# Reordering of the opening phase: small-vector loads, adaLN weight buffers, context token loads, and the head-0 context gather with its decay preparation

A Trainium2 kernel in Tile, reviewed for correctness before it was run.

## The reference

~~~python
import jax, jax.numpy as jnp
from jax import lax
import numpy as np
D_MODEL = 1024
BATCH = 1
SEQ = 512
DEPTH = 1
GRID_W = 64
CTX_LEN = 256
N_HEADS = 4
D_KEY = D_MODEL // 2
D_VAL = D_MODEL
HEAD_K = D_KEY // N_HEADS
HEAD_V = D_VAL // N_HEADS
DECAY_RANK = 16
DECAY_TAU = 16.0
CHUNK = 64
D_CONV = D_MODEL
CONV_W = 3
D_FF = ((-(-8 * D_MODEL // 3)) + 255) // 256 * 256
EPS = 1e-6
IN_SPLITS = (D_KEY, D_KEY, D_VAL, D_VAL, 2 * DECAY_RANK, D_CONV, D_CONV, D_CONV, D_MODEL, D_MODEL)
N_IN = sum(IN_SPLITS)
kernel_name = "hybrid_gla_shortconv_dit_block"
def rmsnorm(x, g):
    xf = x.astype(jnp.float32)
    y = xf * lax.rsqrt(jnp.mean(xf * xf, axis=-1, keepdims=True) + EPS)
    return (y * g.astype(jnp.float32)).astype(x.dtype)
def modulate(h, shift, scale):
    return h * (1.0 + scale[:, None, :]) + shift[:, None, :]
def gla_chunked(q, k, v, log_a, s0):
    Bn, H, T, K = q.shape
    V = v.shape[-1]
    N = T // CHUNK
    f = lambda t: t.astype(jnp.float32).reshape(Bn, H, N, CHUNK, t.shape[-1])
    q, k, v, log_a = f(q), f(k), f(v), f(log_a)
    q = q * (K ** -0.5)
    b = jnp.cumsum(log_a, axis=3)
    b_mid = b[:, :, :, CHUNK // 2 - 1:CHUNK // 2, :]
    b_last = b[:, :, :, CHUNK - 1:, :]
    causal = jnp.tril(jnp.ones((CHUNK, CHUNK), dtype=bool))
    scores = jnp.einsum('bhnik,bhnjk->bhnij', q * jnp.exp(b - b_mid), k * jnp.exp(b_mid - b))
    scores = jnp.where(causal, scores, 0.0)
    o_intra = jnp.einsum('bhnij,bhnjv->bhniv', scores, v)
    kv = jnp.einsum('bhnjk,bhnjv->nbhkv', k * jnp.exp(b_last - b), v)
    decay = jnp.moveaxis(jnp.exp(b_last[:, :, :, 0, :]), 2, 0)
    def step(s, inp):
        d, kv_n = inp
        return d[..., None] * s + kv_n, s
    s_final, s_before = lax.scan(step, s0.astype(jnp.float32), (decay, kv))
    o_inter = jnp.einsum('bhnik,nbhkv->bhniv', q * jnp.exp(b), s_before)
    return (o_intra + o_inter).reshape(Bn, H, T, V), s_final
def gla_bidir(q, k, v, la_f, la_b, s0_f, s0_b):
    o_f, s_f = gla_chunked(q, k, v, la_f, s0_f)
    flip = lambda t: jnp.flip(t, axis=2)
    o_b, s_b = gla_chunked(flip(q), flip(k), flip(v), flip(la_b), s0_b)
    return o_f + flip(o_b), s_f, s_b
def project(h, w_in, w_dec_up, b_dec):
    Bn, T, _ = h.shape
    z = h @ w_in
    q, k, v, g, dd, cb, cc, ch, ga, gb = jnp.split(z, np.cumsum(IN_SPLITS)[:-1].tolist(), axis=-1)
    dd = dd.reshape(Bn, T, 2, DECAY_RANK)
    zd = jnp.einsum('btdr,drk->dbtk', dd, w_dec_up) + b_dec[:, None, None, :]
    log_a = jax.nn.log_sigmoid(zd.astype(jnp.float32)) / DECAY_TAU
    heads = lambda t, hd: t.reshape(Bn, T, N_HEADS, hd).transpose(0, 2, 1, 3)
    return (heads(q, HEAD_K), heads(k, HEAD_K), heads(v, HEAD_V), g,
            heads(log_a[0], HEAD_K), heads(log_a[1], HEAD_K), cb, cc, ch, ga, gb)
def seq_conv(u, w):
    pad = CONV_W // 2
    T = u.shape[1]
    up = jnp.pad(u, ((0, 0), (pad, pad), (0, 0)))
    y = up[:, 0:T] * w[0]
    for j in range(1, CONV_W):
        y = y + up[:, j:j + T] * w[j]
    return y
def merge_branches(o, g, cb, cc, ch, ga, gb, rows, g_head, w_gla_out, w_conv, w_conv_out, w_mix_out):
    Bn, H, T, V = o.shape
    o = rmsnorm(o, g_head).transpose(0, 2, 1, 3).reshape(Bn, T, H * V).astype(g.dtype)
    y_gla = (o * jax.nn.silu(g)) @ w_gla_out
    u = cc * ch
    if rows is None:
        uc = seq_conv(u, w_conv)
    else:
        uc = seq_conv(u.reshape(Bn * rows, T // rows, -1), w_conv).reshape(Bn, T, -1)
    y_conv = (cb * uc) @ w_conv_out
    merged = jax.nn.sigmoid(ga) * y_gla + jax.nn.sigmoid(gb) * y_conv
    return merged @ w_mix_out
def swiglu(h, w_in, w_out):
    a, b = jnp.split(h @ w_in, 2, axis=-1)
    return (jax.nn.silu(a) * b) @ w_out
def setup_inputs(seed: int = 0) -> dict:
    key = jax.random.key(seed)
    ks = jax.random.split(key, 20)
    nrm = lambda k, shape, s: jax.random.normal(k, shape, jnp.float32) * s
    return {
        "x": nrm(ks[0], (BATCH, SEQ, D_MODEL), 1.0),
        "c": nrm(ks[1], (BATCH, D_MODEL), 1.0),
        "ctx": nrm(ks[2], (BATCH, CTX_LEN, D_MODEL), 1.0),
        "c_ctx": nrm(ks[3], (D_MODEL,), 1.0),
        "w_ada": nrm(ks[4], (DEPTH, D_MODEL, 6 * D_MODEL), 0.5 * D_MODEL ** -0.5),
        "b_ada": nrm(ks[5], (DEPTH, 6 * D_MODEL), 0.01),
        "g_mix": 1.0 + nrm(ks[6], (DEPTH, D_MODEL), 0.02),
        "w_in": nrm(ks[7], (DEPTH, D_MODEL, N_IN), D_MODEL ** -0.5),
        "w_dec_up": nrm(ks[8], (DEPTH, 2, DECAY_RANK, D_KEY), DECAY_RANK ** -0.5),
        "b_dec": nrm(ks[9], (DEPTH, 2, D_KEY), 0.1),
        "g_head": 1.0 + nrm(ks[10], (DEPTH, HEAD_V), 0.02),
        "w_gla_out": nrm(ks[11], (DEPTH, D_VAL, D_MODEL), D_VAL ** -0.5),
        "w_conv": nrm(ks[12], (DEPTH, CONV_W, D_CONV), CONV_W ** -0.5),
        "w_conv_out": nrm(ks[13], (DEPTH, D_CONV, D_MODEL), D_CONV ** -0.5),
        "w_mix_out": nrm(ks[14], (DEPTH, D_MODEL, D_MODEL), D_MODEL ** -0.5),
        "g_ffn": 1.0 + nrm(ks[15], (DEPTH, D_MODEL), 0.02),
        "w_ffn_in": nrm(ks[16], (DEPTH, D_MODEL, 2 * D_FF), D_MODEL ** -0.5),
        "w_ffn_out": nrm(ks[17], (DEPTH, D_FF, D_MODEL), D_FF ** -0.5),
        "g_final": 1.0 + nrm(ks[18], (D_MODEL,), 0.02),
    }
def reference(x, c, ctx, c_ctx, w_ada, b_ada, g_mix, w_in, w_dec_up, b_dec, g_head, w_gla_out,
              w_conv, w_conv_out, w_mix_out, g_ffn, w_ffn_in, w_ffn_out, g_final):
    rows = x.shape[1] // GRID_W
    bc = ctx.shape[0]
    zeros_state = jnp.zeros((bc, N_HEADS, HEAD_K, HEAD_V), jnp.float32)
    for l in range(DEPTH):
        last = l == DEPTH - 1
        mod_lat = jnp.split(jax.nn.silu(c) @ w_ada[l] + b_ada[l], 6, axis=-1)
        mod_ctx = jnp.split(jax.nn.silu(c_ctx)[None, :] @ w_ada[l] + b_ada[l], 6, axis=-1)
        sh1, sc1, gt1, sh2, sc2, gt2 = mod_lat
        sh1c, sc1c, gt1c, sh2c, sc2c, gt2c = mod_ctx
        pl = project(modulate(rmsnorm(x, g_mix[l]), sh1, sc1), w_in[l], w_dec_up[l], b_dec[l])
        pc = project(modulate(rmsnorm(ctx, g_mix[l]), sh1c, sc1c), w_in[l], w_dec_up[l], b_dec[l])
        o_c, s_cf, s_cb = gla_bidir(pc[0], pc[1], pc[2], pc[4], pc[5], zeros_state, zeros_state)
        o_l, _, _ = gla_bidir(pl[0], pl[1], pl[2], pl[4], pl[5], s_cf, s_cb)
        mix_l = merge_branches(o_l, pl[3], pl[6], pl[7], pl[8], pl[9], pl[10], rows, g_head[l],
                               w_gla_out[l], w_conv[l], w_conv_out[l], w_mix_out[l])
        x = x + gt1[:, None, :] * mix_l
        if not last:
            mix_c = merge_branches(o_c, pc[3], pc[6], pc[7], pc[8], pc[9], pc[10], None, g_head[l],
                                   w_gla_out[l], w_conv[l], w_conv_out[l], w_mix_out[l])
            ctx = ctx + gt1c[:, None, :] * mix_c
        x = x + gt2[:, None, :] * swiglu(modulate(rmsnorm(x, g_ffn[l]), sh2, sc2), w_ffn_in[l], w_ffn_out[l])
        if not last:
            ctx = ctx + gt2c[:, None, :] * swiglu(modulate(rmsnorm(ctx, g_ffn[l]), sh2c, sc2c),
                                                  w_ffn_in[l], w_ffn_out[l])
    return rmsnorm(x, g_final)
_drawn_inputs = setup_inputs
def setup_inputs(seed=0):
    import zlib
    import numpy as np
    out = dict(_drawn_inputs(seed))
    spreads = {}
    factors = {'ctx': 14.554,
     'c_ctx': 22.611,
     'b_ada': 4.45,
     'g_mix': 6.622,
     'w_dec_up': 3.214,
     'b_dec': 64.0,
     'g_head': 176.717,
     'g_ffn': 64.0,
     'g_final': 23.818}
    for name, (base, spread) in spreads.items():
        noise = np.random.default_rng([zlib.crc32(name.encode()), seed]).standard_normal(out[name].shape)
        drawn = base * np.exp(spread * noise) if base else spread * noise
        out[name] = __import__('jax').numpy.asarray(drawn.astype(out[name].dtype))
    for name, factor in factors.items():
        out[name] = (out[name] * factor).astype(out[name].dtype)
    return out
~~~

## The kernel before

This version passed the check below.

Parts that the change does not touch are left out, as marked.

~~~python
from contextlib import ExitStack
import concourse.bass as bass
import concourse.tile as tile
from concourse import mybir
from concourse._compat import with_exitstack
from concourse.masks import make_identity
F32 = mybir.dt.float32
F32R = mybir.dt.float32r
BF16 = mybir.dt.bfloat16
U8 = mybir.dt.uint8
AF = mybir.ActivationFunctionType
ALU = mybir.AluOpType
PSUM = bass.MemoryType.PSUM
P = 128
D = 1024
KT = D // P
T = 512
TC = 256
NT = T // P
NC_ = TC // P
H = 4
HV = 256
CH = 64
DFF = 2816
FT = DFF // P
EPS = 1e-6
INV_TAU = 1.0 / 16.0
QSCALE = 128.0 ** -0.5
ORDER0 = "17 B 3 B 4 B 6 B 9 B 1 F0 5 B 1 kt0 1 A 4 F1 kv0 4 kt1 1 A 1 A 2 kv1 3 A 3 o 8 A 13 ot"
ORDER = "10 B 1 B 2 B 6 B 9 B 4 B F0 17 kt0 F1 A 2 kv0 2 kt1 11 kv1 A A 1 A A 2 o 33 ot"
ORDER3 = "3 B 4 B 3 B 12 B 4 B B 9 F1 F0 11 kt0 5 kv0 2 kt1 11 kv1 13 o 10 ot"
CQ, CK, CV, CG, CD = 0, 512, 1024, 2048, 3072
CCB, CCC, CCH, CGA, CGB = 3104, 4128, 5152, 6176, 7200
R_GM, R_GF, R_BA, R_GH, R_BD, R_WC, R_N = 0, 8, 16, 64, 66, 74, 98
@with_exitstack
def hybrid_block(ctx: ExitStack, tc: tile.TileContext, x, c, ctxt, c_ctx, w_ada, b_ada, g_mix, w_in,
                 w_dec_up, b_dec, g_head, w_gla_out, w_conv, w_conv_out, w_mix_out, g_ffn,
                 w_ffn_in, w_ffn_out, g_final, out):
    nc = tc.nc
# ... lines 40 to 42 left out
    cst = ctx.enter_context(tc.tile_pool(name="cst", bufs=1))
    wp = ctx.enter_context(tc.tile_pool(name="wp", bufs=3))
    up = ctx.enter_context(tc.tile_pool(name="up", bufs=1))
    sm = ctx.enter_context(tc.tile_pool(name="sm", bufs=4))
    ps = ctx.enter_context(tc.tile_pool(name="ps", bufs=8, space=PSUM))
    NU = 10
    NX = 29
    G3 = 4
    def u2(name, dt=F32, shape=(P, 512)):
        return up.tile(list(shape), dt, tag="u2", name=name, bufs=NU)
    def uv(name, dt=F32, shape=(P, 512)):
        return up.tile(list(shape), dt, tag="uv", name=name, bufs=6)
    def hbig(name):
        t = [up.tile([P, 4, T], F32R, tag="hb", name=f"{name}{i}", bufs=4) for i in range(4)]
        return t[:2], t[2:]
    def uh(name, dt=F32, shape=(P, 512)):
        return up.tile(list(shape), dt, tag="uh", name=name, bufs=8)
    def uo(name, dt=F32, shape=(P, 512)):
        return up.tile(list(shape), dt, tag="uo", name=name, bufs=8)
    def ux(name, dt=F32, shape=(P, 512)):
        return ep.tile(list(shape), dt, tag="ux", name=name, bufs=NX)
    def bank(name, shape=(P, 512)):
        return ps.tile(list(shape), F32, tag="ps", name=name, bufs=3)
    def gbank(name, shape=(P, 512)):
        return ps.tile(list(shape), F32, tag="pg", name=name, bufs=5)
# ... lines 68 to 77 left out
    def f32(ap):
        return ap.bitcast(F32)
    def split(src, hi, lo):
        act_.copy(hi, src)
        dve.tensor_sub(lo, src, f32(hi))
    def raw_unit(src, name):
        a, b = src.shape[0] // P, src.shape[1]
        r = wp.tile([P, a, b], F32, tag="raw", name=f"r_{name}", bufs=4)
        nc.sync.dma_start(r, src.rearrange("(a p) b -> p a b", p=P))
        return r
    def split_raw(r, name):
        shp = list(r.shape)
        hi = wp.tile(shp, F32R, tag="whi", name=f"h_{name}", bufs=4)
        lo = wp.tile(shp, F32R, tag="wlo", name=f"l_{name}", bufs=4)
        split(r, hi, lo)
        return hi, lo
    class Slab:
        def __init__(self, w, c0, n, name, k0=0, k1=KT):
            per = 1024 // n
            self.u = []
            for k in range(k0, k1, per):
                e = min(k + per, k1)
                hl = split_raw(raw_unit(w[k * P:e * P, c0:c0 + n], f"{name}_{k}"), f"{name}_{k}")
                self.u += [(hl, i) for i in range(e - k)]
            self.k0 = k0
        def at(self, k, cs):
            (hi, lo), i = self.u[k - self.k0]
            return hi[:, i, cs], lo[:, i, cs]
    def pe_pin(ins):
        if pinned[0]:
            tc.keep_in_program_order(ins)
    def mm(*a, **k):
        pe_pin(nc.tensor.matmul(*a, **k))
    def tr(*a):
        pe_pin(nc.tensor.transpose(*a))
    def mm3(o, a, b, start, stop):
        mm(o, a[0], b[0], start=start, stop=False)
        mm(o, a[0], b[1], start=False, stop=False)
        mm(o, a[1], b[0], start=False, stop=stop)
    def rstd_of(ss, n, width, name):
        r = sm.tile([P, n], F32, tag=f"rs{n}", name=f"rs_{name}")
        act_.activation(r, ss, AF.Sqrt, bias=eps, scale=1.0 / width)
        dve.reciprocal(r, r)
        return r
    c_rows = cst.tile([16, P], F32, name="c_rows")
    nc.sync.dma_start(c_rows[0:8, :], c.rearrange("o (r f) -> (o r) f", f=P))
    nc.sync.dma_start(c_rows[8:16, :], c_ctx.rearrange("(r f) -> r f", f=P))
    ident = cst.tile([P, P], F32, name="ident")
    make_identity(nc, ident)
    vrow = u2("vrow")
    vec = cst.tile([P, R_N], F32, name="vec")
    def small_vectors():
        for r0, src in ((R_GM, g_mix), (R_GF, g_ffn), (R_BA, b_ada), (R_GH, g_head)):
            n = src.shape[1] // P
            nc.sync.dma_start(vrow[r0:r0 + n, :P], src.rearrange("o (r f) -> (o r) f", f=P))
        nc.sync.dma_start(vrow[R_BD:R_BD + 8, :P], b_dec[0].rearrange("d (r f) -> (d r) f", f=P))
        nc.sync.dma_start(vrow[R_WC:R_WC + 24, :P], w_conv[0].rearrange("d (r f) -> (d r) f", f=P))
    eps = cst.tile([P, 1], F32, name="eps")
    nc.vector.memset(eps, EPS)
    ones = cst.tile([P, P], F32R, name="ones")
    smask = cst.tile([P, TC + T], BF16, name="smask")
    nc.vector.memset(smask, 1.0)
    nc.vector.memset(smask.rearrange("p (n c) -> p n c", c=CH)[:, :, 0:1], 0.0)
    zeros = cst.tile([P, T], BF16, name="zeros")
    nc.vector.memset(zeros, 0.0)
    masks = []
    for d in range(2):
        m = u2(f"m{d}")
        if d == 0:
            nc.vector.memset(m[:, P:2 * P], 1.0)
            nc.vector.tensor_copy(ones, m[:, P:2 * P])
        s = 1 if d == 0 else -1
        nc.gpsimd.memset(m, 1.0)
        nc.gpsimd.affine_select(out=m[:, :P], in_=m[:, :P], compare_op=ALU.is_ge, fill=0.0, base=0,
                                pattern=[[s, P]], channel_multiplier=-s)
        mk = cst.tile([P, NT, P], U8, name=f"mask{d}")
        for s_ in range(NT):
            nc.vector.tensor_copy(mk[:, s_, :], m[:, :P])
        masks.append(mk)
    TP = []
    for d in range(2):
        t = cst.tile([P, NT, P], F32, name=f"TP{d}")
        nc.vector.memset(t, 0.0)
        TP.append(t)
    cps = bank("cps")
    nc.tensor.transpose(cps[:, :16], c_rows, ident[:16, :16])
    c2 = cst.tile([P, 16], F32, name="c2")
    nc.scalar.activation(c2, cps[:, :16], AF.Silu)
    root = sm.tile([P, 1], F32, tag="ss", name="root")
    nc.scalar.activation(root, c2[:, 0:1], AF.Sqrt, bias=eps, scale=0.0)
    c2v = c2.rearrange("p (s k) -> p k s", s=2)
    hp = tc.alloc_tile_pool(name="hp", bufs=1)
    cw = u2("cw", F32, (P, KT, 32))
    nc.vector.memset(cw, 0.0)
    nc.vector.tensor_copy(cw[:, :, 0:2], c2v)
    sel = hp.tile([P, 2, 2], F32, name="sel")
    for s_ in range(2):
        nc.vector.tensor_add(sel[:, s_, :], ident[:, 32 * s_:32 * s_ + 2], ident[:, 64 + 32 * s_:66 + 32 * s_])
    xsT = hp.tile([P, KT, T], F32, name="xsT")
    def token_load(i):
        if i < NT:
            xt = hp.tile([P, D], F32, tag="xt", name=f"xt{i}", bufs=4)
            nc.sync.dma_start(xt, x[i * P:(i + 1) * P, :])
        else:
            xt = wp.tile([P, D], F32, tag="raw", name=f"xt{i}", bufs=4)
            nc.sync.dma_start(xt, ctxt[(i - NT) * P:(i - NT + 1) * P, :])
        return xt
    def normed(i, xt):
        junk = u2(f"junk{i}", BF16, (P, D))
        ss = sm.tile([P, 1], F32, tag="ss", name=f"ss{i}")
        act_.activation(junk, xt, AF.Square, accum_out=ss)
        dve.tensor_scalar_mul(xt, xt, rstd_of(ss, 1, D, f"x{i}"))
    def turn(i, xt, dst, j):
        for hh_ in range(2):
            tp = gbank(f"xtp{i}_{hh_}", (P, 4, P))
            for k in range(4):
                tr(tp[:, k, :], xt[:, (hh_ * 4 + k) * P:(hh_ * 4 + k + 1) * P], ident)
            (act_.copy if hh_ == 0 else dve.tensor_copy)(dst[hh_][:, :, j * P:(j + 1) * P], tp)
    modT = cst.tile([P, KT, 2, 2], F32, name="modT")
    gs = cst.tile([P, KT, 2], F32, name="gs")
    def ada_load(hf):
        us = []
        for k in range(KT):
            src = w_ada[k * P:(k + 1) * P, :2 * D].rearrange("p (s f) -> p s f", s=2)[:, :, hf * 512:(hf + 1) * 512]
            if hf == 0:
                ts = [(uo if s_ else uh)(f"wa{k}{s_}") for s_ in range(2)]
                for s_ in range(2):
                    nc.sync.dma_start(ts[s_], src[:, s_, :])
            else:
                if k % 2 == 0:
                    t = wp.tile([P, 2, 512], F32, tag="raw", name=f"wa1{k}", bufs=4)
                else:
                    t = hp.tile([P, 2, 512], F32, tag="wa", name=f"wa1{k}", bufs=4)
                nc.sync.dma_start(t, src)
                ts = [t[:, s_, :] for s_ in range(2)]
            us.append(ts)
        return us
    def ada_rows(hf, us):
        rows = gbank(f"ada{hf}")
        for k in range(KT):
            for s_ in range(2):
                g_ = 64 * (k % 2) + 32 * s_
                mm(rows[g_:g_ + 32, :], cw[:, k, :], us[k][s_], start=k < 2, stop=k >= KT - 2)
        rsb = u2(f"adar{hf}")
        dve.tensor_copy(rsb, rows)
        return rsb
    hhi, hlo = hbig("h")
    h = [(hhi[k // 4][:, k % 4, :], hlo[k // 4][:, k % 4, :]) for k in range(KT)]
    hc = []
    def mod_split(src, f, j, hi, lo):
        g_, sh = gs[:, f, j:j + 1], modT[:, f, 0, j:j + 1]
        act_.activation(hi, src, AF.Identity, scale=g_, bias=sh)
        dve.tensor_scalar(src, src, g_, sh, ALU.mult, ALU.add)
        dve.tensor_sub(lo, src, f32(hi))
    def mod_cols(hf, rsb):
        cp = gbank(f"adac{hf}")
        for i in range(4):
            mm(cp[:, 4 * i:4 * i + 4], rsb[:, i * P:(i + 1) * P], sel.rearrange("p s c -> p (s c)"), start=True, stop=True)
        fs = slice(4 * hf, 4 * hf + 4)
        ba = vec[:, R_BA:R_BA + 2 * KT].rearrange("p (s f) -> p f s", s=2)
        dve.tensor_tensor(modT[:, fs], cp[:, 0:16].rearrange("p (f s c) -> p f s c", f=4, s=2),
                          ba[:, fs, :].unsqueeze(3).broadcast_to([P, 4, 2, 2]), ALU.add)
        dve.scalar_tensor_tensor(gs[:, fs, :], modT[:, fs, 1, :], 1.0,
                                 vec[:, R_GM + 4 * hf:R_GM + 4 * hf + 4].unsqueeze(2).broadcast_to([P, 4, 2]), ALU.add, ALU.mult)
    def modulate(f):
        mod_split(xsT[:, f, :], f, 0, *h[f])
    def wdu_load():
        wraw = u2("wraw")
        whi_ = u2("wdhi", F32R)
        for d in range(2):
            for r in range(4):
                nc.sync.dma_start(wraw[d * 64 + r * 16:d * 64 + r * 16 + 16, :], w_dec_up[0, d])
        return wraw, whi_
    def wdu_split(wraw, whi_):
        dve.tensor_copy(whi_, wraw)
        for d in range(2):
# ... lines 254 to 256 left out
    wdu = cst.tile([P, 512], F32R, name="wdu")
    ddT = cst.tile([P, TC + T], F32R, name="ddT")
    def proj(slab, j, name, rhs=None, lo=0, n=T, o=None):
        o = bank(name) if o is None else o
        for _ in proj_steps(slab, j, o, rhs, lo, n):
            pass
# ... lines 263 to 270 left out
    def run(steps):
        for _ in steps:
            pass
    pr = [dict(v=[None] * (NC_ + NT)) for _ in range(H)]
    stv = [u2(f"st{i}", F32, (P, 4, P)) for i in range(2)]
    def v_load(hd, q):
# ... lines 277 to 280 left out
    def kq_load(hd, q):
        t = wp.tile([P, 4, 256], F32, tag="raw", name=f"r_kq{hd}_{q}", bufs=4)
        nc.sync.dma_start(t[:, :, 0:P], w_in[q * 512:(q + 1) * 512, CK + hd * P:CK + (hd + 1) * P].rearrange("(a p) b -> p a b", p=P))
        nc.sync.dma_start(t[:, :, P:], w_in[q * 512:(q + 1) * 512, CQ + hd * P:CQ + (hd + 1) * P].rearrange("(a p) b -> p a b", p=P))
        return t
    def slab_split(store, key, q, r, name):
# ... lines 287 to 293 left out
    def v_tile(hd, i):
        units = pr[hd]["vw"]
        o = bank(f"v{hd}_{i}")
        for k in range(KT):
            yield
            a = hc[k] if i < NC_ else h[k]
            j = (i if i < NC_ else i - NC_) * P
            mm3(o[:, :HV], (a[0][:, j:j + P], a[1][:, j:j + P]), units[k], k == 0, k == KT - 1)
        v_done(hd, i, o)
    def v_done(hd, i, o):
# ... lines 304 to 308 left out
        if hd == 0:
            st = stv[i // 4][:, i % 4, :].rearrange("p (d m l r) -> p d m l r", d=2, m=2, l=2)
            ddr = o[:, HV:HV + 32].rearrange("p (d r) -> p d r", d=2)
            ddh = sm.tile([P, 2, 16], F32R, tag="ddh", name=f"ddh{i}", bufs=2)
# ... lines 313 to 316 left out
    def k_tile(hd, ctx_):
        if "kT" not in pr[hd]:
            pr[hd]["kT"] = gp.tile([P, TC + T], F32, tag="kT", name=f"kT{hd}", bufs=2)
        kT = pr[hd]["kT"]
        if ctx_:
            o = bank(f"kc{hd}")
            yield
            yield from proj_steps(pr[hd]["kq"], 0, o, hc, 0, TC)
            act_.copy(kT[:, :TC], o[:, :TC])
        else:
            o = bank(f"kl{hd}")
            yield
            yield from proj_steps(pr[hd]["kq"], 0, o)
            act_.copy(kT[:, TC:], o)
    def q_tile(hd):
        o = bank(f"q{hd}")
        yield
        yield from proj_steps(pr[hd]["kq"], 1, o)
        pr[hd]["qT"] = gp.tile([P, T], F32, tag="qT", name=f"qT{hd}", bufs=2)
        dve.tensor_scalar_mul(pr[hd]["qT"], o, QSCALE)
    def ddt(a, e):
        tp = gbank(f"ddt{a}")
        for i in range(a, e):
            tr(tp[:, (i - a) * P:(i - a + 1) * P], stv[i // 4][:, i % 4, :], ident)
        dve.tensor_copy(ddT[:, a * P:e * P], tp[:, :(e - a) * P])
    NW = HV + 32
    def w0_load(p_):
        r = hp.tile([P, 2, NW + 256], F32, tag="wr", name=f"r_w0{p_}", bufs=3)
        for d0, c0, n in ((0, CV, HV), (HV, CD, 32), (NW, CK, P), (NW + P, CQ, P)):
            nc.sync.dma_start(r[:, :, d0:d0 + n], w_in[p_ * 256:(p_ + 1) * 256, c0:c0 + n].rearrange("(a p) b -> p a b", p=P))
        return r
    def w0_at(k, a, e):
        return tuple(w_[:, k % 2, a:e] for w_ in w0[k // 2])
    def gather_v(os, src, k):
        for i, o in enumerate(os):
            mm3(o[:, :NW], tuple(w_[:, i * P:(i + 1) * P] for w_ in src[k]), w0_at(k, 0, NW), k == 0, k == KT - 1)
    def gather(o, c0, src, k, n=T):
        mm3(o[:, :n], w0_at(k, c0, c0 + P), tuple(w_[:, :n] for w_ in src[k]), k == 0, k == KT - 1)
    w0 = []
    def warm(n):
        for _ in range(n):
            mm(vo[0], zeros[:, :P], zeros, start=True, stop=True)
    vo = [bank(f"v0_{NC_}")]
    was = [ada_load(0)]
    xts = [token_load(i) for i in range(NT)]
    small_vectors()
    wrs = [w0_load(p_) for p_ in range(2)]
    was.append(ada_load(1))
    wrs += [w0_load(p_) for p_ in range(2, 4)]
    wdu_ = wdu_load()
    lat = (xsT[:, :4, :], xsT[:, 4:, :])
    pinned[0] = True
    rsb = ada_rows(0, was[0])
    normed(0, xts[0])
    vps = bank("vps")
    tr(vps[:, :R_N], vrow[:R_N, :P], ident[:R_N, :R_N])
    dve.tensor_copy(vec, vps[:, :R_N])
    mod_cols(0, rsb)
    for i in range(NT):
        if i + 1 < NT:
            normed(i + 1, xts[i + 1])
        warm(3)
        turn(i, xts[i], lat, i)
    warm(6)
    def w0_split(p_):
        w0.append(split_raw(wrs[p_], f"w0{p_}"))
    modulate(0)
    w0_split(0)
    for f in range(1, 4):
        modulate(f)
    w0_split(1)
    wdu_split(*wdu_)
    vo += [(bank if i < 3 else gbank)(f"v0_{NC_ + i}") for i in range(1, NT)]
    ko, qo = gbank("kl0"), gbank("q0")
    def mod_ctx(f):
        t = uh(f"hc{f}", F32R, (P, 2, TC))
        mod_split(xcT[f // 4][:, f % 4, :], f, 1, t[:, 0, :], t[:, 1, :])
        hc.append((t[:, 0, :], t[:, 1, :]))
    def gather_kq(k):
        gather(ko, NW, h, k)
        gather(qo, NW + P, h, k)
    for k in range(KT):
        if k == 3:
            rsb = ada_rows(1, was[1])
        gather_v(vo, h, k)
        if k == 3:
            mod_cols(1, rsb)
            modulate(4)
            w0_split(2)
            modulate(5)
            modulate(6)
            w0_split(3)
            modulate(7)
            xts = [token_load(NT + i) for i in range(NC_)]
            for i in range(NC_):
                normed(NT + i, xts[i])
        gather_kq(k)
        if k == 5:
            xcT = [wp.tile([P, 4, TC], F32, tag="raw", name=f"xcT{i}", bufs=4) for i in range(2)]
            for i in range(NC_):
                turn(NT + i, xts[i], xcT, i)
            for f in range(KT):
                mod_ctx(f)
    hp.release()
    gp = tc.alloc_tile_pool(name="gp", bufs=1)
    og = []
    kT0 = pr[0]["kT"] = gp.tile([P, TC + T], F32, tag="kT", name="kT0", bufs=2)
    act_.copy(kT0[:, TC:], ko)
    pr[0]["qT"] = gp.tile([P, T], F32, tag="qT", name="qT0", bufs=2)
    dve.tensor_scalar_mul(pr[0]["qT"], qo, QSCALE)
    vc = [gbank(f"v0_{i}") for i in range(NC_)]
    kc = gbank("kc0")
    for i in range(NT):
        v_done(0, NC_ + i, vo[i])
    for k in range(KT + 2):
        if k < KT:
            gather_v(vc, hc, k)
        if k >= 2:
            gather(kc, NW, hc, k - 2, TC)
    def head0_ctx():
        for i in range(NC_):
            v_done(0, i, vc[i])
        act_.copy(kT0[:, :TC], kc[:, :TC])
    def g3(name, bufs):
        return gp.tile([P, TC + T], F32, tag="g3", name=name, bufs=bufs)
    NCH, NLC, NS = (TC + T) // CH, T // CH, (TC + T) // P
    orders = [list(range(NS)), [1, 0] + list(range(NS - 1, NC_ - 1, -1))]
    def decays(hd):
        t1s, las, bs = [], [], []
        for d in range(2):
            bd = vec[:, R_BD + d * H + hd:R_BD + d * H + hd + 1]
            t1, la = g3(f"t1_{hd}{d}", G3), g3(f"la_{hd}{d}", G3)
            for (o0, n_) in ((0, TC), (TC, T)):
                z = gbank(f"z{hd}{d}{o0}")
                mm(z[:, :n_], wdu[d * 64:(d + 1) * 64, hd * P:(hd + 1) * P], ddT[d * 64:(d + 1) * 64, o0:o0 + n_],
                                 start=True, stop=True)
                act_.activation(t1[:, o0:o0 + n_], z[:, :n_], AF.Abs, bias=bd)
                dve.tensor_scalar(la[:, o0:o0 + n_], z[:, :n_], bd, 0.0, ALU.add, ALU.min)
            t1s.append(t1)
            las.append(la)
            yield
        for d in range(2):
            act_.activation(t1s[d], t1s[d], AF.Exp, scale=-1.0)
        yield
        for d in range(2):
            act_.activation(t1s[d], t1s[d], AF.Ln, bias=1.0)
            dve.tensor_sub(las[d], t1s[d], las[d])
            b = g3(f"b_{hd}{d}", G3)
            if d == 0:
                dve.tensor_tensor_scan(b, smask, las[d], 0.0, ALU.mult, ALU.add)
            else:
                dve.tensor_tensor_scan(b[:, ::-1], smask, las[d][:, ::-1], 0.0, ALU.mult, ALU.add)
            bs.append(b)
            if d == 0:
                yield
        pr[hd]["b"] = bs
    def scaled(hd):
        kT, qT = pr[hd]["kT"], pr[hd]["qT"]
        pr[hd].update(parts=[], k2s=[None, None], q2s=[None, None], decs=[None, None], kts=[None, None], states=[{}, {}])
        def first(d):
            bc = pr[hd]["b"][d].rearrange("p (n c) -> p n c", c=CH)
            mid, last = (CH // 2 - 1, CH - 1) if d == 0 else (CH // 2, 0)
            lat = bc[:, TC // CH:, :]
            X1 = gp.tile([P, NLC, CH], F32, tag="g2", name=f"X1_{hd}{d}", bufs=6)
            dve.tensor_tensor(X1, lat, lat[:, :, mid:mid + 1].broadcast_to([P, NLC, CH]), ALU.subtract)
# ... lines 482 to 484 left out
        def exps1(d, X1):
            q1 = gp.tile([P, T], F32, tag="g2", name=f"q1_{hd}{d}", bufs=6)
            k1 = gp.tile([P, T], F32, tag="g2", name=f"k1_{hd}{d}", bufs=6)
# ... lines 488 to 490 left out
        def exps2(d, ends, k2):
            q2 = gp.tile([P, T], F32, tag="g2", name=f"q2_{hd}{d}", bufs=6)
            act_.activation(q2, pr[hd]["b"][d][:, TC:], AF.Exp, scale=-INV_TAU)
            act_.activation(k2, k2, AF.Exp, scale=INV_TAU)
            ed = sm.tile([P, NCH], F32, tag="ed", name=f"ed{hd}{d}")
# ... lines 496 to 503 left out
        dve.tensor_mul(q10, q10, qT)
        dve.tensor_mul(k10, k10, kT[:, TC:])
        q11, k11 = exps1(1, X1)
        yield
# ... lines 508 to 512 left out
        dve.tensor_mul(q11, q11, qT)
        dve.tensor_mul(k11, k11, kT[:, TC:])
        yield
        dve.tensor_mul(q21, q21, qT)
        dve.tensor_mul(k21, k21, kT)
        pr[hd]["parts"].append((q11, k11, q21, k21, ed1, 1, 0))
    def scores(hd, d):
        q1, k1, q2, k2, ed, first_half, second_half = pr[hd]["parts"][d]
        F = gbank(f"F{hd}{d}", (P, NT, P))
        mm(F.rearrange("p s c -> p (s c)"), zeros[:, :P], zeros, start=True, stop=True)
        HC = CH // 2
        for s_ in range(NT):
            for c_ in range(2):
                for hf in range(2):
                    ko = c_ * CH + hf * HC
                    q0, q1_ = (c_ * CH, (c_ + 1) * CH) if hf == first_half else (ko, ko + HC)
                    mm(F[ko:ko + HC, s_, q0:q1_], k1[:, s_ * P + ko:s_ * P + ko + HC],
                                     q1[:, s_ * P + q0:s_ * P + q1_], start=True, stop=True)
            ko, qo = first_half * CH, second_half * CH
            mm(F[ko:ko + CH, s_, qo:qo + CH], k2[:, TC + s_ * P + ko:TC + s_ * P + ko + CH],
                             q2[:, s_ * P + qo:s_ * P + qo + CH], start=True, stop=True)
        dve.copy_predicated(TP[d], masks[d], F)
# ... lines 535 to 537 left out
        dve.tensor_tensor(q2p[:, :, second_half, :], q2p[:, :, second_half, :],
                                ed2[:, NC_:, first_half:first_half + 1].broadcast_to([P, NT, CH]), ALU.mult)
        dve.tensor_tensor(k2p[:, :, first_half, :], k2p[:, :, first_half, :],
                                ed2[:, :, second_half:second_half + 1].broadcast_to([P, NS, CH]), ALU.mult)
        dec = sm.tile([P, NS], F32, tag="dec", name=f"dec{hd}{d}")
# ... lines 543 to 546 left out
    def keys(hd, d):
        kt = gp.tile([P, NS - 1, P], F32R, tag="kt", name=f"kt{hd}{d}", bufs=2)
        parts = []
        for a, e in ((0, 2), (2, NS - 1)):
            tp = gbank(f"kt{hd}{d}{a}", (P, 4, P))
            for i in range(a, e):
                s_ = orders[d][i]
                tr(tp[:, i - a, :], pr[hd]["k2s"][d][:, s_ * P:(s_ + 1) * P], ident)
            kl = u2(f"ktl{hd}{d}{a}", F32R, (P, e - a, P))
            split(tp[:, :e - a, :], kt[:, a:e, :], kl)
            parts += [(kt[:, a + i, :], kl[:, i, :]) for i in range(e - a)]
        pr[hd]["kts"][d] = parts
    def recur(hd, d):
        v, kts, decs, states = (pr[hd][n] for n in ("v", "kts", "decs", "states"))
        S = None
        if d == 1:
            pf = gp.tile([P, T], F32, tag="g2", name=f"pf{hd}", bufs=6)
            dve.tensor_add(pf, TP[0].rearrange("p s c -> p (s c)"), TP[1].rearrange("p s c -> p (s c)"))
            pr[hd]["pf"] = [gp.tile([P, T], F32R, tag="g2", name=f"pf{i}{hd}", bufs=6) for i in "hl"]
            split(pf, *pr[hd]["pf"])
        kv = [gbank(f"kv{hd}{d}{i}", (P, 2, HV)) for i in range(3)]
        for i, s_ in enumerate(orders[d][:-1]):
            mm3(kv[i // 2][:, i % 2, :], kts[d][i], v[s_], True, True)
        for i, s_ in enumerate(orders[d][:-1]):
            Sn = gp.tile([P, HV], F32, tag="S", name=f"S{hd}{d}{s_}", bufs=9)
# ... lines 572 to 575 left out
            S = Sn
            states[d][orders[d][i + 1]] = S
    def outputs(hd):
        v, q2s, states = (pr[hd][n] for n in ("v", "q2s", "states"))
        pf = pr[hd]["pf"]
        ss = sm.tile([P, NT], F32, tag="sso", name=f"sso{hd}")
        ops = []
        for s_ in range(NT):
            sl = slice(s_ * P, (s_ + 1) * P)
            if s_ % 2 == 0:
                ob = gbank(f"o{hd}{s_}", (P, 2, HV))
            o = ob[:, s_ % 2, :]
            mm3(o, tuple(w_[:, sl] for w_ in pf), v[NC_ + s_], True, False)
            for d in range(2):
                mm(o, q2s[d][:, sl], states[d][NC_ + s_], start=False, stop=d == 1)
            ops.append(o)
        for s_ in range(NT):
            junk = gp.tile([P, HV], F32, tag="junk", name=f"ju{hd}{s_}")
            act_.activation(junk, ops[s_], AF.Square, accum_out=ss[:, s_:s_ + 1])
        pr[hd]["o"] = ops, rstd_of(ss, NT, HV, f"o{hd}")
    def turned(hd):
        ops, r = pr[hd]["o"]
        ot = [gbank(f"ot{hd}{j}") for j in range(2)]
        for s_ in range(NT):
            on = gp.tile([P, HV], F32, tag="on", name=f"on{hd}{s_}", bufs=2)
            act_.mul(on, ops[s_], r[:, s_:s_ + 1])
            for j in range(2):
                tr(ot[j][:, s_ * P:(s_ + 1) * P], on[:, j * P:(j + 1) * P], ident)
        for j in range(2):
            t = uo(f"og{hd}{j}")
            dve.tensor_scalar_mul(t, ot[j], vec[:, R_GH + j:R_GH + j + 1])
            og.append(t)
    mg = [None] * KT
    slabs = {}
    def g_tile(hd, j):
        o = bank(f"g{hd}_{j}")
        yield
        yield from proj_steps(slabs["g", hd], j, o)
        t = gp.tile([P, T], F32, tag="sg", name=f"sg{hd}_{j}", bufs=3)
# ... lines 615 to 625 left out
    def gb_tile(p_, j):
        o = bank(f"gb{p_}{j}")
        yield
        yield from proj_steps(slabs["gb", p_], j, o)
        mg[2 * p_ + j] = uh(f"m{p_}{j}")
        act_.activation(mg[2 * p_ + j], o, AF.Sigmoid)
    G_ORDER = [("g", 1), ("g", 2), ("gb", 0), ("gb", 1), ("gb", 2), ("g", 3), ("gb", 3)]
# ... lines 633 to 638 left out
                r = v_load(n_, q)
            elif a == "kq":
                r = kq_load(n_, q)
            else:
                c0 = (CG if a == "g" else CGB) + n_ * 256
                r = raw_unit(w_in[q * 512:(q + 1) * 512, c0:c0 + 256], f"{a}{n_}_{q}")
            loaded.append(r)
    splits = [0]
    def split_unit():
        i = splits[0]
        splits[0] += 1
        a, n_, q = queue[i]
        if a == "v":
            v_split(n_, q, loaded[i])
        elif a == "kq":
            kq_split(n_, q, loaded[i])
        else:
            slab_split(slabs, (a, n_), q, loaded[i], f"{a}{n_}_{q}")
        load_unit()
    def fills(hd):
        if hd < 0:
            for j in range(2):
                yield from g_tile(0, j)
        elif hd + 1 < H:
            n_ = hd + 1
            for i in range(NC_ + NT):
                yield from v_tile(n_, i)
            for t in (k_tile(n_, True), k_tile(n_, False), q_tile(n_)):
                yield from t
        else:
            for a, p_ in G_ORDER:
                for j in range(2):
                    yield from (g_tile if a == "g" else gb_tile)(p_, j)
    for _ in range(4):
        load_unit()
    stages = {hd: dict(A=decays(hd), B=scaled(hd)) for hd in range(H)}
    split_unit()
    head0_ctx()
    split_unit()
    ddt(NC_, NC_ + NT)
    SPLITS0 = (3, 7)
    SPLITS = (3, 34, 60, 61)
    SPLITS1 = (25, 34, 60, 61)
    SPLITS3 = (8, 15, 24, 29, 42, 46, 48, 58, 71, 76, 79, 96)
    work, nwork = fills(-1), 0
    def fill(n, hd):
        nonlocal nwork
        for _ in range(n):
            if nwork in (SPLITS0 if hd < 0 else SPLITS1 if hd == 0 else SPLITS if hd + 1 < H else SPLITS3):
                split_unit()
            next(work, None)
            nwork += 1
    fill(4, -1)
    ddt(0, NC_)
    for _ in range(2):
        next(stages[0]["A"])
    fill(5, -1)
    next(stages[0]["A"])
    fill(8, -1)
    run(stages[0]["A"])
    for hd in range(H):
        work, nwork = fills(hd), 0
        for p_ in ((ORDER0 if hd == 0 else ORDER) if hd + 1 < H else ORDER3).split():
            if p_ == "A":
                if hd + 1 < H:
                    next(stages[hd + 1]["A"], None)
            elif p_ == "B":
                next(stages[hd]["B"], None)
            elif p_ in ("ot", "o"):
                (turned if p_ == "ot" else outputs)(hd)
            elif p_[0] in "Fk":
                dict(F=scores, kt=keys, kv=recur)[p_[:-1]](hd, int(p_[-1]))
            else:
                fill(int(p_), hd)
        if hd + 1 < H:
            run(stages[hd + 1]["A"])
# ... lines 715 to 718 left out
    ep = ctx.enter_context(tc.tile_pool(name="ep", bufs=1))
    mod2 = cst.tile([P, KT], F32, name="mod2")
# ... lines 721 to 723 left out
    def ada_tick():
        for m, q, acc in ada_open:
            o = gbank(f"ad{m}{q}")
            if m != 3:
                for i in range(2):
# ... lines 729 to 731 left out
            else:
# ... lines 733 to 735 left out
                nc.vector.tensor_tensor(mod2[:, c_:c_ + 2], o[:, 0:4].rearrange("p (f s) -> p f s", s=2)[:, :, 0],
                                        vec[:, R_BA + 24 + c_:R_BA + 24 + c_ + 2], ALU.add)
        ada_open.clear()
        if not ada_todo:
            return
        m, q = ada_todo.pop(0)
        if m != 3 and q == 0:
            gates[m] = [u2(f"gt{m}{i}") for i in range(2)]
            for i in range(2):
                nc.sync.dma_start(gates[m][i], b_ada[0, m * D + i * 512:m * D + (i + 1) * 512].partition_broadcast(P))
        acc = u2(f"acc{m}{q}", F32, (P, 256))
        for z in range(2):
            c0 = m * D + q * 256
            w_ = raw_unit(w_ada[z * 512:(z + 1) * 512, c0:c0 + 256], f"wa{m}{q}_{z}")
            for k in range(4):
                ck = c2[:, z * 4 + k:z * 4 + k + 1]
# ... lines 752 to 760 left out
    ROWS, GW = T // CH, 64
    cu = []
    for pr in range(KT // 2):
# ... lines 764 to 774 left out
        for j in range(2):
# ... lines 776 to 779 left out
            uc = ux(f"uc{ct}", F32, (P, ROWS, GW))
            w_ = [vec[:, R_WC + i * KT + ct:R_WC + i * KT + ct + 1] for i in range(3)]
            nc.vector.tensor_scalar_mul(uc, t, w_[1])
            nc.vector.scalar_tensor_tensor(uc[:, :, 1:], t[:, :, :GW - 1], w_[0], uc[:, :, 1:], ALU.mult, ALU.add)
# ... lines 784 to 829 left out
    for i in range(2):
        gf = uo(f"gf{i}")
        nc.sync.dma_start(gf, g_ffn[0, i * 512:(i + 1) * 512].partition_broadcast(P))
        nc.vector.scalar_tensor_tensor(gates[4][i], gates[4][i], 1.0, gf, ALU.add, ALU.mult)
    x1 = []
    for t in range(NT):
        xt = [uo(f"x1_{t}{i}") for i in range(2)]
        for i in range(2):
            nc.sync.dma_start(xt[i], x[t * P:(t + 1) * P, i * 512:(i + 1) * 512])
        x1.append(xt)
    sso = cst.tile([P, NT, 2], F32, name="ssm")
# ... lines 841 to 843 left out
    def scale2(t):
        ss = sm.tile([P, 1], F32, tag="ss", name=f"s2_{t}")
# ... lines 846 to 853 left out
    def turn2(t):
        for q in range(2):
            tp = tps[t, q] = (gbank if t < 2 else bank)(f"x1t{t}{q}", (P, 4, P))
            for k in range(4):
                tr(tp[:, k, :], xgs[t, q][:, k * P:(k + 1) * P], ident)
    def add2(t, q):
        tmp = tps[t, q, 0] = u2(f"h2t{t}{q}", F32, (P, 4, P))
# ... lines 861 to 874 left out
    def mix(t, ch, sl_, after=None):
        o = bank(f"mx{ch}{t}")
        for k in range(KT):
            mm3(o, tuple(a[:, t * P:(t + 1) * P] for a in me[k]), sl_.at(k, slice(0, 512)), k == 0, k == KT - 1)
# ... lines 879 to 923 left out
    for pr in range(FT // 2):
        if pr == 0:
            todo = [(ff0["fa"], 0), (ff0["fa"], 1), (ff0["fb"], 0), (ff0["fb"], 1)]
            obs = [gbank(f"f{pr}{i}") for i in range(4)]
            for c0 in (0, 256):
                for i, ((sl_, j), o) in enumerate(zip(todo, obs)):
# ... lines 930 to 948 left out
    for i in range(2):
        nc.sync.dma_start(gfb[i], g_final[i * 512:(i + 1) * 512].partition_broadcast(P))
    sso = cst.tile([P, NT, 3], F32, name="ssf")
    KL = 14
    for ch in range(2):
        sl_ = Slab(w_ffn_out, ch * 512, 512, f"fo{ch}", 0, FT)
        obs = [[((gbank if (t + ch) % 2 else bank)(f"fo{ch}{t}"), 0, 512, 0)] for t in range(NT - ch)]
        if ch == 1:
            obs.append([(mk(f"fo{ch}l{i}"), i * 256, (i + 1) * 256, i) for i, mk in enumerate((bank, gbank))])
        steps = [(k, t, p_) for k in range(KL) for t in range(NT) for p_ in obs[t]]
        steps += [(k, t, p_) for t in range(NT) for p_ in obs[t] for k in range(KL, FT)]
        for k, t, (o, a, e, _) in steps:
            mm3(o[:, :e - a], tuple(w_[:, t * P:(t + 1) * P] for w_ in act[k]), sl_.at(k, slice(a, e)), k == 0, k == FT - 1)
        for t in range(NT):
# ... lines 963 to 970 left out
            else:
                ss = sm.tile([P, 1], F32, tag="ss", name=f"sf{t}")
# ... lines 973 to 978 left out
                for i in range(2):
                    nc.sync.dma_start(out[t * P:(t + 1) * P, i * 512:(i + 1) * 512], x1[t][i])
_INS = ["x", "c", "ctx", "c_ctx", "w_ada", "b_ada", "g_mix", "w_in", "w_dec_up", "b_dec", "g_head", "w_gla_out",
        "w_conv", "w_conv_out", "w_mix_out", "g_ffn", "w_ffn_in", "w_ffn_out", "g_final"]
_OUTS = [((1, 512, 1024), "float32")]
def kernel(**inputs):
# ... lines 985 to 991 left out
    for name in _INS:
        a = _np.ascontiguousarray(inputs[name])
        arrays[f"in_{name}_dram"] = a
        args.append(nc.dram_tensor(f"in_{name}_dram", a.shape, _mybir.dt.from_np(a.dtype), kind="ExternalInput").ap())
    for i, (shape, dtype) in enumerate(_OUTS):
        dt = _mybir.dt.from_np(_np.dtype(dtype))
        args.append(nc.dram_tensor(f"out_{i}_dram", shape, dt, kind="ExternalOutput").ap())
# ... lines 999 to 1003 left out
~~~

## The change

The change shortens the start of the kernel by loading first what is needed first. The norm gain and adaLN bias rows and the x tokens go out ahead of the large weights, and the first half of the adaLN weights moves into the `raw`/`wa` buffers so that context tokens can be loaded early behind it. The token transposes run before the adaLN rows. The remaining small vectors, the decay up-projection split and the latent decay transposes move inside the head-0 context gather, where the tensor engine has other work to overlap.

~~~diff
--- before.py
+++ after.py
@@ -125,14 +125,14 @@
     ident = cst.tile([P, P], F32, name="ident")
     make_identity(nc, ident)
     vrow = u2("vrow")
     vec = cst.tile([P, R_N], F32, name="vec")
-    def small_vectors():
-        for r0, src in ((R_GM, g_mix), (R_GF, g_ffn), (R_BA, b_ada), (R_GH, g_head)):
+    def small_vectors(vs):
+        for r0, src in vs:
             n = src.shape[1] // P
-            nc.sync.dma_start(vrow[r0:r0 + n, :P], src.rearrange("o (r f) -> (o r) f", f=P))
-        nc.sync.dma_start(vrow[R_BD:R_BD + 8, :P], b_dec[0].rearrange("d (r f) -> (d r) f", f=P))
-        nc.sync.dma_start(vrow[R_WC:R_WC + 24, :P], w_conv[0].rearrange("d (r f) -> (d r) f", f=P))
+            for d in range(src.shape[0]):
+                nc.sync.dma_start(vrow[r0 + d * n:r0 + (d + 1) * n, :P], src[d:d + 1, :].rearrange("o (r f) -> (o r) f", f=P))
+    small_vectors(((R_GM, g_mix), (R_BA, b_ada)))
     eps = cst.tile([P, 1], F32, name="eps")
     nc.vector.memset(eps, EPS)
     ones = cst.tile([P, P], F32R, name="ones")
     smask = cst.tile([P, TC + T], BF16, name="smask")
@@ -198,17 +198,17 @@
     def ada_load(hf):
         us = []
         for k in range(KT):
             src = w_ada[k * P:(k + 1) * P, :2 * D].rearrange("p (s f) -> p s f", s=2)[:, :, hf * 512:(hf + 1) * 512]
-            if hf == 0:
+            if hf == 1:
                 ts = [(uo if s_ else uh)(f"wa{k}{s_}") for s_ in range(2)]
                 for s_ in range(2):
                     nc.sync.dma_start(ts[s_], src[:, s_, :])
             else:
                 if k % 2 == 0:
-                    t = wp.tile([P, 2, 512], F32, tag="raw", name=f"wa1{k}", bufs=4)
+                    t = wp.tile([P, 2, 512], F32, tag="raw", name=f"wa0{k}", bufs=4)
                 else:
-                    t = hp.tile([P, 2, 512], F32, tag="wa", name=f"wa1{k}", bufs=4)
+                    t = hp.tile([P, 2, 512], F32, tag="wa", name=f"wa0{k}", bufs=4)
                 nc.sync.dma_start(t, src)
                 ts = [t[:, s_, :] for s_ in range(2)]
             us.append(ts)
         return us
@@ -356,37 +356,36 @@
     def warm(n):
         for _ in range(n):
             mm(vo[0], zeros[:, :P], zeros, start=True, stop=True)
     vo = [bank(f"v0_{NC_}")]
+    xts = [token_load(i) for i in range(NT)]
     was = [ada_load(0)]
-    xts = [token_load(i) for i in range(NT)]
-    small_vectors()
     wrs = [w0_load(p_) for p_ in range(2)]
     was.append(ada_load(1))
     wrs += [w0_load(p_) for p_ in range(2, 4)]
+    small_vectors(((R_GF, g_ffn), (R_GH, g_head), (R_BD, b_dec[0]), (R_WC, w_conv[0])))
+    xcs = [token_load(NT + i) for i in range(NC_)]
     wdu_ = wdu_load()
     lat = (xsT[:, :4, :], xsT[:, 4:, :])
     pinned[0] = True
-    rsb = ada_rows(0, was[0])
+    vps = bank("vps")
+    tr(vps[:, :64], vrow[:64, :P], ident[:64, :64])
+    dve.tensor_copy(vec[:, :64], vps[:, :64])
     normed(0, xts[0])
-    vps = bank("vps")
-    tr(vps[:, :R_N], vrow[:R_N, :P], ident[:R_N, :R_N])
-    dve.tensor_copy(vec, vps[:, :R_N])
-    mod_cols(0, rsb)
     for i in range(NT):
         if i + 1 < NT:
             normed(i + 1, xts[i + 1])
-        warm(3)
         turn(i, xts[i], lat, i)
-    warm(6)
+    rsb = ada_rows(0, was[0])
+    mod_cols(0, rsb)
+    warm(9)
     def w0_split(p_):
         w0.append(split_raw(wrs[p_], f"w0{p_}"))
     modulate(0)
     w0_split(0)
     for f in range(1, 4):
         modulate(f)
     w0_split(1)
-    wdu_split(*wdu_)
     vo += [(bank if i < 3 else gbank)(f"v0_{NC_ + i}") for i in range(1, NT)]
     ko, qo = gbank("kl0"), gbank("q0")
     def mod_ctx(f):
         t = uh(f"hc{f}", F32R, (P, 2, TC))
@@ -406,16 +405,15 @@
             modulate(5)
             modulate(6)
             w0_split(3)
             modulate(7)
-            xts = [token_load(NT + i) for i in range(NC_)]
             for i in range(NC_):
-                normed(NT + i, xts[i])
+                normed(NT + i, xcs[i])
         gather_kq(k)
         if k == 5:
             xcT = [wp.tile([P, 4, TC], F32, tag="raw", name=f"xcT{i}", bufs=4) for i in range(2)]
             for i in range(NC_):
-                turn(NT + i, xts[i], xcT, i)
+                turn(NT + i, xcs[i], xcT, i)
             for f in range(KT):
                 mod_ctx(f)
     hp.release()
     gp = tc.alloc_tile_pool(name="gp", bufs=1)
@@ -427,13 +425,20 @@
     vc = [gbank(f"v0_{i}") for i in range(NC_)]
     kc = gbank("kc0")
     for i in range(NT):
         v_done(0, NC_ + i, vo[i])
-    for k in range(KT + 2):
-        if k < KT:
-            gather_v(vc, hc, k)
-        if k >= 2:
-            gather(kc, NW, hc, k - 2, TC)
+    def head0_gather():
+        for k in range(KT + 2):
+            if k < KT:
+                gather_v(vc, hc, k)
+            if k >= 2:
+                gather(kc, NW, hc, k - 2, TC)
+            if k == 5:
+                ddt(NC_, NC_ + NT)
+                wdu_split(*wdu_)
+                vps2 = gbank("vps2")
+                tr(vps2[:, :R_N], vrow[:R_N, :P], ident[:R_N, :R_N])
+                dve.tensor_copy(vec[:, 64:], vps2[:, 64:R_N])
     def head0_ctx():
         for i in range(NC_):
             v_done(0, i, vc[i])
         act_.copy(kT0[:, :TC], kc[:, :TC])
@@ -671,12 +676,12 @@
                     yield from (g_tile if a == "g" else gb_tile)(p_, j)
     for _ in range(4):
         load_unit()
     stages = {hd: dict(A=decays(hd), B=scaled(hd)) for hd in range(H)}
+    head0_gather()
+    split_unit()
     split_unit()
     head0_ctx()
-    split_unit()
-    ddt(NC_, NC_ + NT)
     SPLITS0 = (3, 7)
     SPLITS = (3, 34, 60, 61)
     SPLITS1 = (25, 34, 60, 61)
     SPLITS3 = (8, 15, 24, 29, 42, 46, 48, 58, 71, 76, 79, 96)
~~~

## The check

The check is the build for the chip, then a run in the instruction-level simulator with its race detector on. The run must end, and the outputs must be finite and agree with the reference within bounds. The ways it can end:

A. it passes
B. a data race: two accesses to the same memory (SBUF, PSUM or DRAM) that nothing orders, a PSUM bank conflict among them
C. a semaphore race: a wait that different increments can meet, or an increment or clear that is not ordered with a wait and can change what the wait sees
D. deadlock or hang: instructions wait on each other for ever, whether the build finds the cycle, the simulator stops, or the run times out
E. NaN or inf turns up in an output or on the way
F. wrong values: finite, but they differ from the reference by more than the check allows
G. a read of memory that was never written or still holds another tile's data, or an access out of bounds
H. the build refuses the kernel: no space, an operand or instruction that the hardware rules do not allow, or a check of the builder such as low-precision accumulation
I. the chip stops the program with an error

## The review, before the run

**Least trusted place: the first `vec` transpose.** `tr(vps[:, :64], vrow[:64, :P], ...)` reads rows 0..63. Rows 8..15 (`R_GF`) arrive only in the second `small_vectors` call. That call precedes the transpose in the code, so the tracked dependency makes the transpose wait and no row is unwritten.

The danger is a cycle. The `R_GF` load is traced after `w0_load(3)`. That load needs a fourth `wr` slot out of `bufs=3`, so it waits for `w0_split(0)`. The split follows `modulate(0)`, which needs `mod_cols(0)`, `vec[:, :64]` and therefore `R_GF`. If the sync DMAs kept strict program order, this would never resolve.

They do not. No pin is visible on `nc.sync.dma_start`, `vrow` already owns its slot, and ready work may pass a load that waits for a slot. The old version already relied on this. `wraw` was loaded after the blocked `w0_load(3)`, yet it precedes `adar0` and `junk0` in the order of first writes of tag `u2`, and both of those precede `w0_split(0)`. That version built.

**`u2` slots (10).** `vrow` and `wraw` now live until `head0_gather`.
- First writes go `vrow, m0, m1, cw, wraw, junk0..3, adar0`, which is ten.
- `adar1` then takes a slot freed by a mask or junk tile. Slots come from a free pool, so a long-lived `vrow` does not block a ring.

**`raw` slots (4).** `wa00, wa02, wa04, wa06` are freed by `ada_rows(0)`. The two `xcs` follow, then the two `xcT`, which makes four. `load_unit` comes after the context turns and `mod_ctx`. No tile waits on a later one.

**`uh`/`uo` (8 each).** `ada_load(1)` fills both, and `ada_rows(1)` at `k == 3` releases them. `mod_ctx` needs eight `uh` only at `k == 5`. Reused names such as `wa00` have a precedent: the old code used `wa10` and `wa11` twice.

**PSUM.**
- Tag `ps` has three banks: `cps` and `vps` are freed by their evacuations, then `vo[0..2]` hold all three.
- Tag `pg` has five: `vo[3]`, `ko`, `qo` are held in the main loop, with two left for `ada1`, `adac1` and the turns.
- In `head0_gather`, `vc` (2), `kc`, `ddt2` and `vps2` make exactly five. They need only the evacuations of `ko`, `qo` and `vo[3]`, which precede the call.
- - The later `ddt(0, NC_)` and `z` tiles take the banks freed by the `ddT` and `vec` copies and by `head0_ctx`.
- `vps2` and `ddt2` sit in banks apart from the open `vc` and `kc` groups. This matters because the Trainium skill's page "PSUM — Partial Sum Buffer" says a first matmul clears the written bits over the whole bank on its quadrants.

**`warm(9)`.** It writes `vo[0]` after `vps`, and `gather_v` restarts that group with `start=True` at `k == 0`.

**Early `ddt(NC_, NC_ + NT)`.** It reads `stv` blocks 2..5. All are written by the `v_done(0, NC_ + i, vo[i])` loop before `head0_gather()` is called. Blocks 0 and 1 are read by `ddt(0, NC_)`, still after `head0_ctx()`.

**`wdu` and `vec[:, 64:]`.** Their readers are `decays`, `turned` and the convolution. The generators are created before `head0_gather()` but first advanced after it. Columns 64..97 are copied from columns 64..97 of a full 98-row transpose.

**Row layout.** `b_dec[0]` gives n=4, rows 66..69 and 70..73. `w_conv[0]` gives n=8, rows 74..97. `b_ada` gives rows 16..63. These are the old positions.

**`whi`/`wlo` (4).** The two `split_unit()` calls follow the whole gather in program order, so `w0[0]` and `w0[1]` can be released. Two units are still split before the first `fill`.

**`hp.release()`.** Every `wr`, `wa`, `xt` and `sel` reader precedes it, and `xcs` is in `wp`.

**Numerics.** The same operands and accumulation order are kept.

Chances: A 0.88, B 0.01, C 0.005, D 0.05, E 0.01, F 0.02, G 0.01, H 0.01, I 0.005.

Forecast: A.

## The result

The version passed the check. It also gave the right result on a Trainium2 chip.

## An earlier try

An earlier version of this change deadlocked:

~~~text
DeadlockException: Deadlock detected!
Tile v0_4_371 (needed by I-381, InstMatmult from kernel.py::110) is waiting for a slot of tag 'ps' of pool 'ps' (bufs=3); all of that tag's slots are held by v0_2_138, v0_3_370, vps_236.
If the tiles on a line above must be live at the same time, raise bufs= for their tag or give some of them another tag.
  line 1003, in kernel: with _tile.TileContext(nc) as tc:
~~~

From that version to this one:

~~~diff
--- before.py
+++ after.py
@@ -429,20 +429,21 @@
     def head0_gather():
         for k in range(KT + 2):
             if k < KT:
                 gather_v(vc, hc, k)
             if k >= 2:
                 gather(kc, NW, hc, k - 2, TC)
             if k == 5:
                 ddt(NC_, NC_ + NT)
                 wdu_split(*wdu_)
-                tr(vps[:, 64:R_N], vrow[64:R_N, :P], ident[64:R_N, 64:R_N])
-                dve.tensor_copy(vec[:, 64:], vps[:, 64:R_N])
+                vps2 = gbank("vps2")
+                tr(vps2[:, :R_N], vrow[:R_N, :P], ident[:R_N, :R_N])
+                dve.tensor_copy(vec[:, 64:], vps2[:, 64:R_N])
     def head0_ctx():
         for i in range(NC_):
             v_done(0, i, vc[i])
         act_.copy(kT0[:, :TC], kc[:, :TC])
     def g3(name, bufs):
         return gp.tile([P, TC + T], F32, tag="g3", name=name, bufs=bufs)
     NCH, NLC, NS = (TC + T) // CH, T // CH, (TC + T) // P
     orders = [list(range(NS)), [1, 0] + list(range(NS - 1, NC_ - 1, -1))]
     def decays(hd):
~~~

## Why

**The `ps` banks, which the earlier try decides.** Tag `ps` has three slots (`bufs=3`). In the earlier try the code order was as follows:

1. `tr(vps[:, :64], ...)` takes a slot.
2. `warm(9)` first writes `vo[0]`, which is `v0_2`.
3. In the main loop at `k = 0`, `gather_v(vo, h, k)` writes `v0_2`, then `v0_3`, then `v0_4`. With `NC_ = 2`, `v0_4` is `i = 2`.
4. After that loop, `v_done` reads the `vo` tiles.
5. Last, in `head0_gather` at `k == 5`, `vps` is written and read again.

So the waiter, the first matmul of `v0_4`, stands before the last use of every holder. The builder named exactly those holders: "held by v0_2_138, v0_3_370, vps_236". The later transpose into `vps` could not go ahead, because `tr` and `mm` pass through `pe_pin` and `pinned[0] = True` holds the tensor engine to program order. The remaining matmuls of `v0_2` and `v0_3` were behind `v0_4` in the same order.

In this version the last access to `vps` is `dve.tensor_copy(vec[:, :64], vps[:, :64])`, traced before `warm(9)`. Its slot returns, and `vo[0..2]` fill the three banks. The late half uses `vps2 = gbank("vps2")`, in the other tag.

**The `pg` banks.** There are five. In the main loop `vo[3]`, `ko` and `qo` hold three. Their evacuations (`act_.copy(kT0[:, TC:], ko)`, the `QSCALE` multiply and `v_done`) are traced before `head0_gather()`. Inside it, two `vc` banks, `kc`, the `ddt` bank and `vps2` make five. The `ddt` bank is also freed by its own copy.

**The first 64 rows of `vrow`.** The transpose reads rows 8 to 15, which are loaded by the second `small_vectors` call, traced after `w0_load(3)`. That load waits for the `wr` slot (`bufs=3`) freed by `w0_split(0)`, which itself stands behind `mod_cols(0)`. This is no cycle, because the `g_ffn` load writes `vrow`, which already has its slot, and may pass the waiting load. The previous version had a like order: `wraw` was loaded after `w0_load(3)`, yet had to take its `u2` slot before `junk0`. It needed the same freedom if `act_` and `dve` are held to program order as the tensor engine is; their definitions are among the lines left out.

**The early `ddt(NC_, NC_ + NT)`.** It reads `stv` blocks 2 to 5. The loop `v_done(0, NC_ + i, vo[i])` writes them before `head0_gather()` is called. Calling the gather above that loop would transpose blocks not yet written (not run).

**Late `vec` and `wdu`.** The columns from 64 on hold `R_GH`, `R_BD` and `R_WC`. `mod_cols` reads only `R_GM` and `R_BA` columns, all below 64. `decays` reads `R_BD` and `wdu`, but it is a generator and is first advanced after `head0_gather()`. Had `R_GM` or `R_BA` stood past column 63, `mod_cols(0)` would have read unwritten columns (not run).

**The `raw` slots.** `wa00`, `wa02`, `wa04` and `wa06` fill four. `ada_rows(0)` frees them, and two `xcs` plus two `xcT` again make four.

**What is not settled.** Nothing shows why `vps2` transposes all 98 rows rather than rows 64 to 97, or whether that matters beyond the change of bank. Whether `vps2` would also build on tag `ps` was not run. The `raw`, `u2` and `uh`/`uo` counts rest on reading the code and on the pass, not on a run that isolates them. No timings are shown.

## On a chip

A simulator pass alone would leave open what real PSUM state does to accumulation. The skill page "PSUM — Partial Sum Buffer" says the written bits persist from earlier programs in the same process and that a first matmul clears them over a whole bank in the quadrants it writes. For this version the result reports a right answer on a Trainium2 chip; how many runs that covers, and whether the new order is faster, is not shown.

## The review in hindsight

The forecast was right. The step that decided it was "`cps` and `vps` are freed by their evacuations, then `vo[0..2]` hold all three". That is exactly the count the earlier try got wrong, with `vps` still held when `v0_4` asked for a bank. The `pg` count of five in `head0_gather`, with `vps2` in it, completed the argument.

One weakness is the ranking. The review called the first `vec` transpose and its `R_GF` load the least trusted place and gave the `ps` tag a single line. It put the evacuation of `vps` before the `vo` tiles, but did not write down that `pe_pin` would stop a later release from coming early. With that pin tag `ps` has no slack: three slots, three `vo` tiles, and any other holder with a pinned use after the first matmul of `v0_4` closes the cycle.

The handling of the `R_GF` load was sound. It suspected a cycle, followed it through `w0_load(3)` and `w0_split(0)`, and closed it with the slot that `vrow` already owns and the earlier passing version's order of `wraw` before `junk0`.

## What to carry to other kernels

When a tile's use is split into an early half and a late half, its slot is held from the first write to the last access. Count the tag again over everything written in between. If an engine is pinned to program order, find the first instruction that needs a slot when all are taken and check whether at least one holder's last use stands before it; in the earlier try here three holders' last uses all stood after it, and the build stopped. Giving the late half its own tile, in a tag with a free slot at that point, removed the cycle.
